# Finer loading of the grouped FFN up-projection weights: the doubled quarter loads and the fourth-quarter accumulation split into separate DMAs with their own semaphores, and the Pool sums reordered

A Trainium2 kernel in raw Bass, reviewed for correctness before it was run.

## The reference

~~~python
import jax, jax.numpy as jnp
from jax import lax
import numpy as np
D_MODEL = 1024
BATCH = 1
SEQ = 512
DEPTH = 1
D_MIX = D_MODEL
D_HG = D_MIX // 2
HG_HEAD_DIM = 128
HG_HEADS = D_HG // HG_HEAD_DIM
D_RG = D_MIX - D_HG
RG_BLOCKS = 8
RG_BLOCK_DIM = D_RG // RG_BLOCKS
RG_CONV_W = 4
RG_CONV_LEFT = RG_CONV_W // 2
RG_C = 8.0
D_FF = 2816
CHUNK = 64
EPS = 1e-6
N_MOD = 9
IN_COLS = 5 * D_HG + 2 * D_RG
kernel_name = "hymba_hgrn2_rglru_macaron_adaln"
def rms_norm(x, gain):
    xf = x.astype(jnp.float32)
    y = xf * lax.rsqrt(jnp.mean(xf * xf, axis=-1, keepdims=True) + EPS)
    return (y * gain.astype(jnp.float32)).astype(x.dtype)
def modulate(h, shift, scale):
    return h * (1 + scale[:, None, :]) + shift[:, None, :]
def swiglu(h, w1, w3, w2):
    return (jax.nn.silu(h @ w1) * (h @ w3)) @ w2
def gla_chunk_scan(q, k, v, log_g):
    B, T, H, dk = q.shape
    dv = v.shape[-1]
    n = T // CHUNK
    def to_chunks(a):
        return a.astype(jnp.float32).reshape(B, n, CHUNK, H, a.shape[-1]).transpose(1, 0, 3, 2, 4)
    qc, kc, vc, gc = to_chunks(q), to_chunks(k), to_chunks(v), to_chunks(log_g)
    mask = jnp.tril(jnp.ones((CHUNK, CHUNK), dtype=bool))[:, :, None]
    def step(S, inp):
        qb, kb, vb, gb = inp
        b = jnp.cumsum(gb, axis=-2)
        b_last = b[..., -1:, :]
        o_inter = jnp.einsum('bhck,bhkv->bhcv', qb * jnp.exp(b), S)
        diff = b[..., :, None, :] - b[..., None, :, :]
        decay = jnp.exp(jnp.where(mask, diff, -jnp.inf))
        scores = jnp.einsum('bhtk,bhsk,bhtsk->bhts', qb, kb, decay)
        o = o_inter + jnp.einsum('bhts,bhsv->bhtv', scores, vb)
        S = (jnp.exp(b_last[..., 0, :])[..., None] * S
             + jnp.einsum('bhck,bhcv->bhkv', kb * jnp.exp(b_last - b), vb))
        return S, o
    S0 = jnp.zeros((B, H, dk, dv), jnp.float32)
    _, o = lax.scan(step, S0, (qc, kc, vc, gc))
    return o.transpose(1, 0, 3, 2, 4).reshape(B, T, H, dv).astype(q.dtype)
def layer_lower_bound(lb_param, layer):
    s = jax.nn.softmax(lb_param.astype(jnp.float32), axis=0)
    return (jnp.cumsum(s, axis=0) - s[0])[layer + 1]
def hgrn2_mixer(q_raw, f_fwd_raw, f_bwd_raw, i_raw, g_raw, lb_fwd, lb_bwd, norm_gain):
    B, T, _ = q_raw.shape
    split = lambda a: a.reshape(B, T, HG_HEADS, HG_HEAD_DIM)
    q = split(jax.nn.silu(q_raw))
    v = split(i_raw)
    def direction(f_raw, lb, reverse):
        f = lb + (1 - lb) * jax.nn.sigmoid(f_raw.astype(jnp.float32))
        k = split((1 - f).astype(q_raw.dtype))
        lg = split(jnp.log(f))
        if reverse:
            return gla_chunk_scan(q[:, ::-1], k[:, ::-1], v[:, ::-1], lg[:, ::-1])[:, ::-1]
        return gla_chunk_scan(q, k, v, lg)
    o = direction(f_fwd_raw, lb_fwd, False) + direction(f_bwd_raw, lb_bwd, True)
    o = rms_norm(o, norm_gain).reshape(B, T, D_HG)
    return o * jax.nn.silu(g_raw)
def centred_dwconv(x, w, b):
    y = lax.conv_general_dilated(
        x, w[:, None, :].astype(x.dtype), window_strides=(1,),
        padding=[(RG_CONV_LEFT, RG_CONV_W - 1 - RG_CONV_LEFT)],
        dimension_numbers=('NWC', 'WIO', 'NWC'), feature_group_count=x.shape[-1])
    return y + b
def rglru_direction(xc, w_a, b_a, w_x, b_x, lam, reverse):
    B, T, _ = xc.shape
    xf = xc.astype(jnp.float32)
    xb = xf.reshape(B, T, RG_BLOCKS, RG_BLOCK_DIM)
    r = jax.nn.sigmoid(jnp.einsum('btnd,nde->btne', xb, w_a.astype(jnp.float32)).reshape(B, T, D_RG)
                       + b_a.astype(jnp.float32))
    i = jax.nn.sigmoid(jnp.einsum('btnd,nde->btne', xb, w_x.astype(jnp.float32)).reshape(B, T, D_RG)
                       + b_x.astype(jnp.float32))
    log_a = -RG_C * r * jax.nn.softplus(-lam.astype(jnp.float32))
    a = jnp.exp(log_a)
    u = jnp.sqrt(-jnp.expm1(2 * log_a)) * (i * xf)
    def combine(e1, e2):
        a1, b1 = e1
        a2, b2 = e2
        return a1 * a2, a2 * b1 + b2
    _, h = lax.associative_scan(combine, (a, u), axis=1, reverse=reverse)
    return h
def rglru_mixer(rx, rgate, conv_w, conv_b,
                wa_f, ba_f, wx_f, bx_f, lam_f, wa_b, ba_b, wx_b, bx_b, lam_b):
    xc = centred_dwconv(rx, conv_w, conv_b)
    h = (rglru_direction(xc, wa_f, ba_f, wx_f, bx_f, lam_f, False)
         + rglru_direction(xc, wa_b, ba_b, wx_b, bx_b, lam_b, True))
    return h.astype(rx.dtype) * jax.nn.gelu(rgate)
def setup_inputs(seed: int = 0) -> dict:
    key = jax.random.key(seed)
    ks = jax.random.split(key, 40)
    f32 = jnp.float32
    nrm = lambda k, shape, fan_in: jax.random.normal(k, shape, f32) * (fan_in ** -0.5)
    gain = lambda k, shape: 1.0 + 0.05 * jax.random.normal(k, shape, f32)
    small = lambda k, shape: 0.01 * jax.random.normal(k, shape, f32)
    def lam_init(k):
        a_c = jax.random.uniform(k, (DEPTH, D_RG), f32, 0.9, 0.999)
        a0 = a_c ** (1.0 / RG_C)
        return jnp.log(a0) - jnp.log1p(-a0)
    return {
        "x": jax.random.normal(ks[0], (BATCH, SEQ, D_MODEL), f32),
        "c": jax.random.normal(ks[1], (BATCH, D_MODEL), f32),
        "w_ada": nrm(ks[2], (DEPTH, D_MODEL, N_MOD * D_MODEL), D_MODEL),
        "b_ada": small(ks[3], (DEPTH, N_MOD * D_MODEL)),
        "ffn1_norm": gain(ks[4], (DEPTH, D_MODEL)),
        "ffn1_w1": nrm(ks[5], (DEPTH, D_MODEL, D_FF), D_MODEL),
        "ffn1_w3": nrm(ks[6], (DEPTH, D_MODEL, D_FF), D_MODEL),
        "ffn1_w2": nrm(ks[7], (DEPTH, D_FF, D_MODEL), D_FF),
        "mix_norm": gain(ks[8], (DEPTH, D_MODEL)),
        "w_in": nrm(ks[9], (DEPTH, D_MODEL, IN_COLS), D_MODEL),
        "hg_lb_fwd": jax.random.normal(ks[10], (DEPTH + 1, D_HG), f32),
        "hg_lb_bwd": jax.random.normal(ks[11], (DEPTH + 1, D_HG), f32),
        "hg_out_norm": gain(ks[12], (DEPTH, HG_HEAD_DIM)),
        "rg_conv_w": nrm(ks[13], (DEPTH, RG_CONV_W, D_RG), RG_CONV_W),
        "rg_conv_b": small(ks[14], (DEPTH, D_RG)),
        "rg_wa_fwd": nrm(ks[15], (DEPTH, RG_BLOCKS, RG_BLOCK_DIM, RG_BLOCK_DIM), RG_BLOCK_DIM),
        "rg_ba_fwd": small(ks[16], (DEPTH, D_RG)),
        "rg_wx_fwd": nrm(ks[17], (DEPTH, RG_BLOCKS, RG_BLOCK_DIM, RG_BLOCK_DIM), RG_BLOCK_DIM),
        "rg_bx_fwd": small(ks[18], (DEPTH, D_RG)),
        "rg_lam_fwd": lam_init(ks[19]),
        "rg_wa_bwd": nrm(ks[20], (DEPTH, RG_BLOCKS, RG_BLOCK_DIM, RG_BLOCK_DIM), RG_BLOCK_DIM),
        "rg_ba_bwd": small(ks[21], (DEPTH, D_RG)),
        "rg_wx_bwd": nrm(ks[22], (DEPTH, RG_BLOCKS, RG_BLOCK_DIM, RG_BLOCK_DIM), RG_BLOCK_DIM),
        "rg_bx_bwd": small(ks[23], (DEPTH, D_RG)),
        "rg_lam_bwd": lam_init(ks[24]),
        "w_out": nrm(ks[25], (DEPTH, D_MIX, D_MODEL), D_MIX),
        "ffn2_norm": gain(ks[26], (DEPTH, D_MODEL)),
        "ffn2_w1": nrm(ks[27], (DEPTH, D_MODEL, D_FF), D_MODEL),
        "ffn2_w3": nrm(ks[28], (DEPTH, D_MODEL, D_FF), D_MODEL),
        "ffn2_w2": nrm(ks[29], (DEPTH, D_FF, D_MODEL), D_FF),
        "final_norm": gain(ks[30], (D_MODEL,)),
    }
def reference(x, c, w_ada, b_ada, ffn1_norm, ffn1_w1, ffn1_w3, ffn1_w2, mix_norm, w_in,
              hg_lb_fwd, hg_lb_bwd, hg_out_norm, rg_conv_w, rg_conv_b,
              rg_wa_fwd, rg_ba_fwd, rg_wx_fwd, rg_bx_fwd, rg_lam_fwd,
              rg_wa_bwd, rg_ba_bwd, rg_wx_bwd, rg_bx_bwd, rg_lam_bwd,
              w_out, ffn2_norm, ffn2_w1, ffn2_w3, ffn2_w2, final_norm):
    split_idx = [D_HG, 2 * D_HG, 3 * D_HG, 4 * D_HG, 5 * D_HG, 5 * D_HG + D_RG]
    for l in range(DEPTH):
        mod = jax.nn.silu(c) @ w_ada[l] + b_ada[l]
        sh1, sc1, g1, sh2, sc2, g2, sh3, sc3, g3 = jnp.split(mod, N_MOD, axis=-1)
        h = modulate(rms_norm(x, ffn1_norm[l]), sh1, sc1)
        x = x + 0.5 * g1[:, None, :] * swiglu(h, ffn1_w1[l], ffn1_w3[l], ffn1_w2[l])
        h = modulate(rms_norm(x, mix_norm[l]), sh2, sc2)
        z = h @ w_in[l]
        q_raw, f_fwd_raw, f_bwd_raw, i_raw, g_raw, rx, rgate = jnp.split(z, split_idx, axis=-1)
        o_hg = hgrn2_mixer(q_raw, f_fwd_raw, f_bwd_raw, i_raw, g_raw,
                           layer_lower_bound(hg_lb_fwd, l), layer_lower_bound(hg_lb_bwd, l),
                           hg_out_norm[l])
        o_rg = rglru_mixer(rx, rgate, rg_conv_w[l], rg_conv_b[l],
                           rg_wa_fwd[l], rg_ba_fwd[l], rg_wx_fwd[l], rg_bx_fwd[l], rg_lam_fwd[l],
                           rg_wa_bwd[l], rg_ba_bwd[l], rg_wx_bwd[l], rg_bx_bwd[l], rg_lam_bwd[l])
        y = jnp.concatenate([o_hg, o_rg], axis=-1) @ w_out[l]
        x = x + g2[:, None, :] * y
        h = modulate(rms_norm(x, ffn2_norm[l]), sh3, sc3)
        x = x + 0.5 * g3[:, None, :] * swiglu(h, ffn2_w1[l], ffn2_w3[l], ffn2_w2[l])
    return rms_norm(x, final_norm)
_drawn_inputs = setup_inputs
def setup_inputs(seed=0):
    import zlib
    import numpy as np
    out = dict(_drawn_inputs(seed))
    spreads = {}
    factors = {'ffn1_norm': 2.912,
     'hg_lb_fwd': 8.0,
     'hg_lb_bwd': 8.0,
     'hg_out_norm': 7.455,
     'rg_conv_b': 4.27,
     'rg_ba_fwd': 64.0,
     'rg_bx_fwd': 44.125,
     'rg_ba_bwd': 64.0,
     'rg_bx_bwd': 38.383,
     'ffn2_norm': 6.084}
    for name, (base, spread) in spreads.items():
        noise = np.random.default_rng([zlib.crc32(name.encode()), seed]).standard_normal(out[name].shape)
        drawn = base * np.exp(spread * noise) if base else spread * noise
        out[name] = __import__('jax').numpy.asarray(drawn.astype(out[name].dtype))
    for name, factor in factors.items():
        out[name] = (out[name] * factor).astype(out[name].dtype)
    return out
~~~

## The kernel before

This version passed the check below.

Parts that the change does not touch are left out, as marked.

~~~python
from contextlib import ExitStack
from itertools import islice
import numpy as np
import concourse.bass as bass
from concourse import mybir
F32 = mybir.dt.float32
F32R = mybir.dt.float32r
U8 = mybir.dt.uint8
ALU = mybir.AluOpType
ACT = mybir.ActivationFunctionType
P = 128
HALF = P // 2
T = 512
HT = T // 2
D = 1024
FF = 2816
KD = D // P
KF = FF // P
TC = T // P
HEADS = 4
RT = 4
N_MOD = 9
EPS = 1e-6
UNIT = KD * P
LINES = 256
PHASE = 128
GAP = LINES // 4
HALF_UNITS = KF // 2
PAIR_UNITS = HALF_UNITS - 4
LEVELS = (64, 32, 16, 8, 4, 2, 1)
PLAIN = 4
U_FFN1 = 0
U_DOWN1 = U_FFN1 + 2 * PLAIN
U_MIX = U_DOWN1 + KF
N_Z = 28
U_OUT = U_MIX + N_Z
U_FFN2 = U_OUT + 8
U_DOWN2 = U_FFN2 + 2 * PLAIN
N_UNITS = U_DOWN2 + KF
DOWN_AT = (U_DOWN1, U_DOWN2)
PAIRS = (KF - PLAIN) // 2
GROUPS = 2 * PAIRS
PRODUCTS = 7
B21, NT3, T1, NT4, T2, B12, B11 = range(PRODUCTS)
Z_UNITS = ([("v", 0), ("v", 1)] + [("rx", i) for i in range(4)] + [("v", 2), ("v", 3)]
# ... lines 46 to 48 left out
EVACS = [sum(w != "v" for w, _ in Z_UNITS[:m + 1]) for m in range(len(Z_UNITS))]
TANH_MIN = -1.0 + 2.0 ** -24
OUT_BLOCKS = ([(k, o) for k in range(6) for o in range(4)] + [(k, o) for k in range(5) for o in (4, 5)]
              + [(k, o) for k in (6, 7) for o in range(4)] + [(k, o) for k in (5, 6, 7) for o in (4, 5)]
              + [(k, o) for o in (6, 7) for k in range(KD)])
Z_COLUMN = {"q": 0, "f": 512, "b": 1024, "v": 1536, "g": 2048, "rx": 2560, "gate": 3072}
BLOCKS = 4
LAST = BLOCKS - 1
COLUMNS = 32
DOWN_ROWS, MIX_ROWS = 40, 8
MODS = ("sc1", "sh1", "g1", "sh2", "sc2", "g2", "sh3", "sc3", "g3")
MOD_AT = {"sh1": 0, "sc1": 1, "g1": 2, "sh2": 3, "sc2": 4, "g2": 5, "sh3": 6, "sc3": 7, "g3": 8}
VEC = {}
# ... lines 62 to 66 left out
N_VEC = _at
def build(nc, xt, wu, ws, wada, c_rows, vecs_in, bd_in, consts_in, out):
    with ExitStack() as ctx:
# ... lines 70 to 78 left out
        def sem(name):
            return ctx.enter_context(nc.semaphore(name))
# ... lines 81 to 133 left out
        lox, off = at("lox", [P, 3, T], F32R, on_line(off, PHASE + 192))
        sraw_a = (sraw_a0, raw[:].rearrange("p u (q n) -> p (u q) n", q=2))
        sraw_b = (sraw_b0, sraw_b1)
        g2_at = on_line(off, PHASE)
# ... lines 138 to 188 left out
        psum = ctx.enter_context(nc.psum_tensor("psum", [P, 8, T], F32))
# ... lines 190 to 208 left out
        V_BANK = (2, 5, 3, 4)
        SQUARES_AT = (0, 8, 18, 26)
        ADDED_AT = (0, 4, 7, 13)
        USED_AT = (0, 3, 7, 8)
        SLOT2 = (0, 1, 2, 3, 2, 3, 1, 3)
        FREED2 = (0, 0, 0, 0, 1, 1, 2, 3)
        ROOTS_AT = (0, 1, 3, 4)
        X_AT = (0, 0, 10, 18)
        def x_at(n, d, hf=0):
            return X_AT[n] + d + 1 + 2 * hf
        def scaled(n, d):
            if n == 2 and d % 3 == 2:
                return csum[:, 0:T]
            return tmp[:, d % (3 if n == 2 else 2), :]
        def tile_at(n, d, hf):
            if n == 1:
                return KD + (d + 5 if d >= 4 else d + 1 + 4 * hf)
            return KD + 12 + d + 1
        vecs_loaded, mix_loaded = sem("vecs_loaded"), sem("mix_loaded")
        x_loaded = [sem(f"x_loaded{i}") for i in range(4)]
        first_loaded = [sem(f"first_loaded{i}") for i in range(4 * BLOCKS)]
        rows_done, rows_copied, rows_added = sem("rows_done"), sem("rows_copied"), sem("rows_added")
        block_summed, block_ready, cs32_zero = sem("block_summed"), sem("block_ready"), sem("cs32_zero")
        late_added = sem("late_added")
        extra_loaded = [sem(f"extra_loaded{i}") for i in range(2)]
        ada_loaded = [sem(f"ada_loaded{i}") for i in range(4)]
        raw_loaded = [sem(f"raw_loaded{i}") for i in range(2)]
        hi_done, lo_done, unit_used = sem("hi_done"), sem("lo_done"), sem("unit_used")
        ones_set, cs_done, small_done = sem("ones_set"), sem("cs_done"), sem("small_done")
        ada_added, mod_ready = sem("ada_added"), sem("mod_ready")
        cols_ready = sem("cols_ready")
        c_loaded, csr_loaded, csr_done = sem("c_loaded"), sem("csr_loaded"), sem("csr_done")
        sq_done, sq_added, sq_used = sem("sq_done"), sem("sq_added"), sem("sq_used")
        rms_done, rinv_done = sem("rms_done"), sem("rinv_done")
        rb_done, htmp_done = sem("rb_done"), sem("htmp_done")
        hhi_done, hlo_done = sem("hhi_done"), sem("hlo_done")
        zq_done, gelu_done = sem("zq_done"), sem("gelu_done")
        silu_done, gate_prod, ghi_done, glo_done = sem("silu_done"), sem("gate_prod"), sem("ghi_done"), sem("glo_done")
        half_done, x_part = sem("half_done"), sem("x_part")
        base_loaded = [sem(f"base_loaded{i}") for i in range(2)]
        third_loaded = [sem(f"third_loaded{i}") for i in range(2)]
        sum_loaded = [sem(f"sum_loaded{i}") for i in range(2)]
        xs_done, shi_done, slo_done, prod_done = sem("xs_done"), sem("shi_done"), sem("slo_done"), sem("prod_done")
        p1_copied, evac_done, silu2_done, g2_done = sem("p1_copied"), sem("evac_done"), sem("silu2_done"), sem("g2_done")
        g2hi_done, g2lo_done = sem("g2hi_done"), sem("g2lo_done")
        h32_done, t32_done, fhi_done, flo_done = sem("h32_done"), sem("t32_done"), sem("fhi_done"), sem("flo_done")
        x_ready, out_ready, stored = sem("x_ready"), sem("out_ready"), sem("stored")
        masks_set = sem("masks_set")
        v_copied, z_evac, rxp_zero = sem("v_copied"), sem("z_evac"), sem("rxp_zero")
        conv_step, xc_ready = sem("conv_step"), sem("xc_ready")
        uhi_done, ulo_done = sem("uhi_done"), sem("ulo_done")
        sh_hi_done, sh_lo_done = sem("sh_hi_done"), sem("sh_lo_done")
        sh_copied, sh_added, first_scaled = sem("sh_copied"), sem("sh_added"), sem("first_scaled")
        rb_copied = sem("rb_copied")
        xsw_loaded = [sem(f"xsw_loaded{i}") for i in range(2)]
        gates_summed, gate_evac, tanh_done, a_done = sem("gates_summed"), sem("gate_evac"), sem("tanh_done"), sem("a_done")
        a2_done, one_a2, root_done = sem("a2_done"), sem("one_a2"), sem("root_done")
        rg_step, rg_scanned = sem("rg_step"), sem("rg_scanned")
        clamped, k_done, ln_done = sem("clamped"), sem("k_done"), sem("ln_done")
        cum_step, cum_ready, tot_ready, etot_done = sem("cum_step"), sem("cum_ready"), sem("tot_ready"), sem("etot_done")
        odd_done = sem("odd_done")
        dif_done, dec_done, qk_done, far_done = sem("dif_done"), sem("dec_done"), sem("qk_done"), sem("far_done")
        scored, blk_copied, blk_masked = sem("scored"), sem("blk_copied"), sem("blk_masked")
        pv_done, osb_done, osq_done, osum_done = sem("pv_done"), sem("osb_done"), sem("osq_done"), sem("osum_done")
        orms_done, orinv_done, orb_done = sem("orms_done"), sem("orinv_done"), sem("orb_done")
        on_step, on_done, yrg_done, yhi_done, y_ready = (sem("on_step"), sem("on_done"), sem("yrg_done"),
                                                         sem("yhi_done"), sem("y_ready"))
        def vec(name, i=0, n=1):
            return vecs[:, VEC[name] + i:VEC[name] + i + n]
        def mod(name, i=0, n=1):
            m = MODS.index(name) * KD + i
            return mods[:, m:m + n]
        SHIFT = ("sh1", "sh2", "sh3")
        STEPS = 4 + len(LEVELS)
        COARSE = (3, 4)
        W = 32
        PHASES, FINE = STEPS - 1, STEPS - 1 - COARSE[-1]
        STEPS_AT = ([[0], [1, 2]] + [[g + 1] for g in range(2, 10)],
                    [[0, 1], [2], [3, 4], [5, 6], [7], [8, 9], [10]])
        QG_COUNT = {z: 1 + sum(w in "qg" for w, _ in Z_UNITS[:m]) for m, z in enumerate(Z_UNITS) if z[0] in "qg"}
        Z_ACT_AT = ((0, 3, 5, 7, 8), (0, 3, 4, 6, 9), (0, 3, 5, 7, 9))
        Z_DVE_AT = ((2, 5, 5, 8, 10), (1, 4, 5, 8, 10), (1, 4, 5, 8, 10))
        def gate_bank(dr, ct):
            return 6 - 4 * (dr and ct % 2)
        def evac_wait(eng, h, s):
            if s <= COARSE[-1]:
                eng.wait_ge(blk_copied, 4 * h + min(s, 3) + 1)
            else:
                eng.wait_ge(blk_masked, (FINE + 1) * h + s - COARSE[-1])
        def quarter(j, s, q):
            if isinstance(j, int):
                return ws[8 * j + 4 * s + q]
            return ws[bass.ds(8 * j + (4 * s + q), 1)].rearrange("a p n -> p (a n)")
        def twice(ap):
            return ap.unsqueeze(1).broadcast_to([P, 2, T])
        def opens(j):
            return isinstance(j, int) and j % PAIRS == 0
        def pair(t, n, j):
# ... lines 307 to 321 left out
        FORM_ORDER = ((T1, 0), (NT3, 3), (T2, 1), (NT4, 2))
        def phase(h, s):
            return PHASES * h + (s if s < 4 else s - 1)
        def score_bank(h, s):
            return bank[4 + phase(h, s) % 2]
        def phase_before(h, s, n):
            p = phase(h, s) - n
            return (p // PHASES, (0, 1, 2, 4, 5, 6, 7, 8, 9, 10)[p % PHASES]) if p >= 0 else None
        def decays(h, e):
            return psum[:, 2:4, :] if 0 < h < 3 and e % 2 else dec[:, e % 2]
        block = ctx.enter_context(nc.Block())
        @block.sync
        def _(sp_):
            sp_.dma_start(vecs[:], vecs_in).then_inc(vecs_loaded, 16)
            sp_.dma_start(ident[:], consts_in[:, 0:P]).then_inc(vecs_loaded, 16)
            for i in range(4):
                n = KD // 4
                sp_.dma_start(x[:, n * i:n * i + n, :], xt[n * P * i:n * P * i + n * P].rearrange("(d p) t -> p d t", p=P)
                              ).then_inc(x_loaded[i], 16)
            for q in range(BLOCKS):
                for i in range(4):
                    n = 4 * q + i
                    sp_.dma_start(early[:, q, 2 * i:2 * i + 2, :].rearrange("p k c -> p (k c)"), wada[n]
                                  ).then_inc(first_loaded[n], 16)
                if q < 2:
                    for u in range(2):
                        sp_.dma_start((raw, raw2)[q][:, u, :], wu[2 * q + u]
                                      ).then_inc((raw_loaded, extra_loaded)[q][u], 16)
                if q == LAST - 1:
                    sp_.dma_start(csr0[:], c_rows).then_inc(c_loaded, 16)
            def unit_pair(j):
                for s in range(2):
                    sp_.wait_ge(lo_done, 2 * j + (s - 1))
                    sp_.dma_start(raw[:, s, :], wu[bass.ds(2 * j + s, 1)].rearrange("a p n -> p (a n)")
                                  ).then_inc(raw_loaded[s], 16)
            def load_group(j, s):
                if not opens(j):
                    sp_.wait_ge(slo_done, 8 * j + (4 * s - 6))
                for i in range(2):
                    sp_.dma_start(sraw_a[s][:, 2 * i:2 * i + 2, :], twice(quarter(j, s, i))).then_inc(base_loaded[s], 16)
                if not opens(j):
                    sp_.wait_ge(slo_done, 8 * j + (4 * s - 4))
                sp_.dma_start(sraw_b[s][:], quarter(j, s, 2)).then_inc(third_loaded[s], 16)
            for n in range(2):
                u_down = DOWN_AT[n]
                with sp_.Fori(2 if n == 0 else U_DOWN1 // 2 + 1, u_down // 2 - 1) as j:
                    unit_pair(j)
                if n == 0:
                    sp_.wait_ge(lo_done, 5)
                load_group(PAIRS * n, 0)
                with sp_.Fori(u_down // 2 - 1, u_down // 2) as j:
                    unit_pair(j)
                sp_.wait_ge(lo_done, u_down)
                load_group(PAIRS * n, 1)
                with sp_.Fori(PAIRS * n + 1, PAIRS * (n + 1)) as j:
                    for s in range(2):
                        load_group(j, s)
                sp_.wait_ge(slo_done, 4 * GROUPS * (n + 1) - 2)
                for u in (u_down, u_down + 1):
                    sp_.dma_start(raw[:, u % 2, :], wu[u]).then_inc(raw_loaded[u % 2], 16)
            with sp_.Fori(U_DOWN2 // 2 + 1, N_UNITS // 2) as j:
                unit_pair(j)
            for hf in range(2):
                for d in range(KD):
                    sp_.wait_ge(out_ready, KD * hf + d + 1)
                    sp_.dma_start(out[d * P:(d + 1) * P, cols(hf)], outt[:, d, cols(hf)]).then_inc(stored, 16)
            sp_.wait_ge(stored, 16 * 2 * KD)
        @block.gpsimd
        def _(pool):
            def add_third_squares():
                for i, (dst, src, behind) in enumerate(((slice(0, 2), slice(2, 4), 4), (0, 1, 4), (2, 3, 6), (0, 2, 6),
                                                        (0, 1, 7), (0, 3, 8))):
                    pool.wait_ge(sq_done, SQUARES_AT[2] + behind)
                    if i:
                        pool.wait_ge(sq_added, ADDED_AT[2] + i)
                    nc.gpsimd.tensor_tensor(sq[:, dst, :], sq[:, dst, :], sq[:, src, :], ALU.add).then_inc(sq_added, 1)
            def add_squares(n, part):
                sq = squares(n)
                if part == 0:
                    pool.wait_ge(sq_done, SQUARES_AT[n] + 4)
                    nc.gpsimd.tensor_tensor(sq[:, 0:2, :], sq[:, 0:2, :], sq[:, 2:4, :], ALU.add).then_inc(sq_added, 1)
                    pool.wait_ge(sq_added, ADDED_AT[n] + 1)
                    nc.gpsimd.tensor_tensor(sq[:, 0, :], sq[:, 0, :], sq[:, 1, :], ALU.add).then_inc(sq_added, 1)
                else:
                    pool.wait_ge(sq_done, SQUARES_AT[n] + 6)
                    nc.gpsimd.tensor_tensor(sq[:, 0, :], sq[:, 0, :], sq[:, 1, :], ALU.add).then_inc(sq_added, 1)
            def add_fourth(j, s):
                pool.wait_ge(base_loaded[s], 32 * j + 32)
                pool.dma_start(sraw_a[s][:, 1:3, :], twice(quarter(j, s, 3)), accum_op=ALU.add
                               ).then_inc(sum_loaded[s], 16)
            def long_sums(j, s):
                if not (opens(j) and s == 0):
                    pool.wait_ge(slo_done, 8 * j + (4 * s - 1))
                pool.wait_ge(sum_loaded[s], 16 * j + 16)
                nc.gpsimd.tensor_tensor(xs[:, 0, :], sraw_a[s][:, 2, :], sraw_a[s][:, 0, :], ALU.add).then_inc(xs_done, 1)
                pool.wait_ge(third_loaded[s], 16 * j + 16)
                pool.wait_ge(xs_done, 4 * j + (2 * s + 1))
                nc.gpsimd.tensor_tensor(xs[:, 1, :], xs[:, 0, :], sraw_b[s][:], ALU.add).then_inc(xs_done, 1)
            def up_sums(n):
                j0 = PAIRS * n
                add_fourth(j0, 0)
                long_sums(j0, 0)
                add_fourth(j0, 1)
                with pool.Fori(j0, j0 + PAIRS - 1) as j:
                    long_sums(j, 1)
                    add_fourth(j + 1, 0)
                    long_sums(j + 1, 0)
                    add_fourth(j + 1, 1)
                long_sums(j0 + PAIRS - 1, 1)
            def load_row(r):
                if r % (DOWN_ROWS + MIX_ROWS) >= 4:
                    pool.wait_ge(ada_added, r - 3)
                pool.dma_start(ada[r % 4][:], wada[16 + r]).then_inc(ada_loaded[r % 4], 16)
            def down_rows(n):
                pool.wait_ge(slo_done, 4 * GROUPS * (n + 1))
                pool.dma_start(csr[:], c_rows).then_inc(csr_loaded, 16)
                first, behind = (0, DOWN_ROWS) if n == 0 else (DOWN_ROWS + MIX_ROWS, 8 * (N_MOD - 2))
                for r in range(first, behind):
                    if r == first + 2:
                        pool.wait_ge(prod_done, PRODUCTS * GROUPS * (n + 1))
                    load_row(r)
                    if r == 28:
                        add_squares(1, 0)
            up_sums(0)
            down_rows(0)
            add_squares(1, 1)
            pool.wait_ge(unit_used, U_MIX)
            pool.wait_ge(sq_used, USED_AT[2])
            pool.dma_start(bd[:], bd_in).then_inc(mix_loaded, 16)
            pool.dma_start(mask_f, consts_in[:, P + T:P + T + 5 * 32]).then_inc(mix_loaded, 16)
            pool.dma_start(resets[:], consts_in[:, P:P + T]).then_inc(mix_loaded, 16)
            def square_a(dr, ct):
                gi = RT * dr + ct
                pool.wait_ge(a_done, gi + 1)
                if gi >= 2:
                    pool.wait_ge(one_a2, gi - 1)
                nc.gpsimd.tensor_tensor(a2[:, ct % 2, :], ra[:, ct, :], ra[:, ct, :], ALU.mult).then_inc(a2_done, 1)
            for r in range(DOWN_ROWS, DOWN_ROWS + MIX_ROWS):
                load_row(r)
            for ct in range(RT):
                square_a(0, ct)
            for ct in range(RT):
                square_a(1, ct)
            add_third_squares()
            up_sums(1)
            down_rows(1)
# ... lines 468 to 470 left out
        def _(act):
            def hi(j, slot):
                act.wait_ge(raw_loaded[slot], 16 if isinstance(j, int) and j == 0 else 16 * j)
                if not (isinstance(j, int) and j == 0):
                    act.wait_ge(unit_used, 2 * j + (slot - 1))
                nc.scalar.activation(whi[:, slot, :], raw[:, slot, :], ACT.Copy).then_inc(hi_done, 1)
# ... lines 477 to 550 left out
            def up_step(n, f, fp, i):
                j = (U_FFN1, U_FFN2)[n] // 2 + 2 * i + fp
                is_early = n == 0 and f < 2
                is_last = f == PLAIN - 1
                if n and f == 0:
                    act.wait_ge(first_scaled, 1)
                    act.wait_ge(sh_added, 1)
                    nc.scalar.activation(silu_of, silu_of, ACT.Silu, bias=sh_sum[:, 0:1]).then_inc(silu_done, 1)
                    hi(j + 2, 0)
                    act.wait_ge(gate_prod, PLAIN + 1)
                    nc.scalar.activation(ghi2[:, f, :], g32_of, ACT.Copy).then_inc(ghi_done, 1)
                    return
                if is_last or n and f == 1:
                    pass
                elif not is_early:
                    hi(j + 1, 0)
                elif f:
                    hi_second(0)
                act.wait_ge(unit_used, 2 * j + 1)
                if n or f:
                    act.wait_ge(gate_prod, f + PLAIN * n)
                nc.scalar.activation(silu_of, bank[fp], ACT.Silu).then_inc(silu_done, 1)
                if is_last:
                    group_upper(PAIRS * n, 0, 0)
                    group_upper(PAIRS * n, 0, 1)
                elif not is_early:
                    hi(j + 1, 1)
                elif f:
                    hi_second(1)
                act.wait_ge(gate_prod, f + (PLAIN * n + 1))
                nc.scalar.activation(ghi2[:, f, :], g32_of, ACT.Copy).then_inc(ghi_done, 1)
            def group_upper(j, s, part):
                if opens(j) and s == 0:
                    if part < 2:
                        act.wait_ge(unit_used, DOWN_AT[j // PAIRS] - 1 + part)
                else:
                    act.wait_ge(prod_done, 14 * j + (7 * s - (5, 3, 1, 0)[part]))
                if part == 3:
                    act.wait_ge(third_loaded[s], 16 * j + 16)
                if part < 2:
                    act.wait_ge(sum_loaded[s], 16 * j + 16)
                    src, dst = sraw_a[s][:, 2 * part:2 * part + 2, :], hi4[:, part]
                elif part == 2:
                    act.wait_ge(xs_done, 4 * j + (2 * s + 2))
                    src, dst = xs[:], hix[:, 0:2, :]
                else:
                    src, dst = sraw_b[s][:], hix[:, 2, :]
                nc.scalar.activation(dst, src, ACT.Copy).then_inc(shi_done, 1)
            def first_copy(j, s):
                act.wait_ge(prod_done, 14 * j + (7 * s + 1))
                if not opens(j):
                    act.wait_ge(evac_done, 8 * j + (4 * s - 7))
                nc.scalar.activation(p1c[:, s, :], sum_bank(0, s), ACT.Copy).then_inc(p1_copied, 1)
            def group_silu(j):
                act.wait_ge(prod_done, 14 * j + 7)
                if opens(j):
                    act.wait_ge(gate_prod, PLAIN * (j // PAIRS + 1))
                else:
                    act.wait_ge(g2_done, 2 * j)
                nc.scalar.activation(silu2[:, 0:HT], sum_bank(6, 0), ACT.Silu).then_inc(silu2_done, 1)
                act.wait_ge(evac_done, 8 * j + 4)
                nc.scalar.activation(silu2[:, HT:2 * T], csum[:, HT:2 * T], ACT.Silu).then_inc(silu2_done, 1)
            def g2_upper(n, i):
                j = PAIRS * n + i
                act.wait_ge(g2_done, 2 * j + 2)
                act.wait_ge(prod_done, PRODUCTS * (GROUPS * (n + 1) - 1) + min(i // 2 + 2, 5))
                nc.scalar.activation(pair(ghi2, n, j), pair(g2, n, j), ACT.Copy).then_inc(g2hi_done, 1)
            def form_upper(n, i):
                f, t = FORM_ORDER[i]
                act.wait_ge(t32_done, 4 * n + i + 1)
                nc.scalar.activation(forms[:, f - 1, 0, :], t32[:, t, :], ACT.Copy).then_inc(fhi_done, 1)
            def group_phase(j, s, last=False):
                first_copy(j, s)
                if last:
                    n = j // PAIRS
                    act.wait_ge(prod_done, PRODUCTS * (GROUPS * (n + 1) - 1) + 2)
                    hi_u(DOWN_AT[n])
                    act.wait_ge(prod_done, PRODUCTS * (GROUPS * (n + 1) - 1) + 4)
# ... lines 629 to 636 left out
            def ffn_up(n):
                j0 = PAIRS * n
                for f in range(PLAIN):
                    up_step(n, f, f % 2, f // 2)
                    if 0 < f < 3:
                        form_upper(n, 2 * f - 2)
                        form_upper(n, 2 * f - 1)
                group_upper(j0, 0, 2)
                group_upper(j0, 0, 3)
                nc.scalar.preload_act_table(ACT.Silu)
                group_phase(j0, 0)
                group_phase(j0, 1)
                with act.Fori(j0 + 1, j0 + PAIRS - 1) as j:
                    group_phase(j, 0)
                    group_phase(j, 1)
                group_phase(j0 + PAIRS - 1, 0)
                group_phase(j0 + PAIRS - 1, 1, last=True)
            def ffn_down(n):
                norm = (1, 3)[n]
                u0 = DOWN_AT[n]
                nc.scalar.preload_act_table(ACT.Sqrt)
                for half in range(2):
                    u = u0 + HALF_UNITS * half
                    if not half:
                        for i in range(HALF_UNITS):
                            if i < PAIRS:
# ... lines 663 to 716 left out
            def z_post(m):
# ... lines 718 to 726 left out
                if what == "rx":
                    nc.scalar.activation(rxp[:, i, 2:2 + T], src, ACT.Copy).then_inc(z_evac, 1)
                elif what == "g":
                    nc.scalar.activation(sg[:, i, :], src, ACT.Tanh, scale=0.5).then_inc(z_evac, 1)
                elif what == "gate":
                    act.wait_ge(rg_scanned, RT + i + 1)
                    nc.scalar.activation(gg[:, i, :], src, ACT.Copy).then_inc(z_evac, 1)
# ... lines 734 to 781 left out
            def decay(h, e):
                if 2 <= e < 8:
                    act.wait_ge(qk_done, 10 * h + e - 1)
                elif h:
                    act.wait_ge(qk_done, 10 * (h - 1) + 8)
                if e == 0:
# ... lines 788 to 791 left out
                    nc.scalar.activation(decays(h, 0), cum[:, h % 2], ACT.Exp).then_inc(dec_done, 1)
                elif e == 8:
                    act.wait_ge(scored, STEPS * h + 8)
                    nc.scalar.activation(qk[:, 0, :, 1:T:2], w3[:, h % 2, 1:3, 1:T:2], ACT.Copy, scale=-1.0).then_inc(odd_done, 1)
                elif e == 1:
                    for lane in range(2):
                        for c in range(TC):
# ... lines 799 to 957 left out
        def _(dve):
# ... lines 959 to 1032 left out
            def h_scaled(n, d, hf=0):
# ... lines 1034 to 1036 left out
                if n == 2 and d >= 3:
                    dve.wait_ge(hlo_done, tile_at(n, d - 3, 0))
                    dve.wait_ge(h32_done, KD + d - 2)
                elif n != 2 and d >= 2:
                    dve.wait_ge(hlo_done, tile_at(n, d - 2, 1 if d >= 4 else hf))
                by = scale[:, KD * n + d:KD * n + d + 1]
                if n == 2:
                    nc.vector.scalar_tensor_tensor(scaled(n, d), x[:, d, :], by, rb(n), ALU.mult, ALU.mult
                                                   ).then_inc(htmp_done, 1)
                elif d >= 4:
                    two = [t.rearrange("p (h t) -> p h t", h=2) for t in (tmp[:, d % 2, :], x[:, d, :])]
                    nc.vector.scalar_tensor_tensor(two[0], two[1], by, psum[:, 6:8, 0:HT], ALU.mult, ALU.mult
# ... lines 1049 to 1089 left out
            def up_step(n, f, fp, i):
# ... lines 1091 to 1110 left out
                if is_last:
                    group_lower(PAIRS * n, 0, 0)
                elif n and f == 1:
                    pass
                elif after_first:
                    lo(j + 1, 0)
                dve.wait_ge(unit_used, 2 * j + 2)
# ... lines 1118 to 1121 left out
                if is_last:
                    group_lower(PAIRS * n, 0, 1)
                elif after_first:
                    lo(j + 1, 1)
                dve.wait_ge(ghi_done, f + (PLAIN * n + 1))
# ... lines 1127 to 1186 left out
            def group_lower(j, s, part):
# ... lines 1188 to 1190 left out
                if part < 2:
                    src, up, dst = sraw_a[s][:, 2 * part:2 * part + 2, :], hi4[:, part], lo4[:, part]
                elif part == 2:
                    src, up, dst = xs[:], hix[:, 0:2, :], lox[:, 0:2, :]
                else:
                    src, up, dst = sraw_b[s][:], hix[:, 2, :], lox[:, 2, :]
                nc.vector.tensor_tensor(dst, src, up, ALU.subtract).then_inc(slo_done, 1)
            def middle_sums(j, s):
                dve.wait_ge(prod_done, 14 * j + (7 * s + 5))
                dve.wait_ge(p1_copied, 2 * j + (s + 1))
                if not (opens(j) and s == 0):
                    dve.wait_ge(evac_done, 8 * j + 4 * s)
                nc.vector.tensor_tensor(u2[:], sum_bank(4, s), p1c[:, s, :], ALU.subtract).then_inc(evac_done, 1)
# ... lines 1204 to 1206 left out
            def last_sums(j, s):
                dve.wait_ge(prod_done, 14 * j + (7 * s + 6))
                dve.wait_ge(evac_done, 8 * j + (4 * s + 2))
                if s:
                    dve.wait_ge(silu2_done, 2 * j + 2)
                elif opens(j):
                    dve.wait_ge(glo_done, PLAIN * (j // PAIRS + 1))
                else:
# ... lines 1215 to 1269 left out
            def ffn_up(n):
                j0 = PAIRS * n
                for f in range(PLAIN):
                    up_step(n, f, f % 2, f // 2)
# ... lines 1274 to 1277 left out
                    if f == 2:
                        for i in range(4):
                            form_lower(n, i)
                group_lower(j0, 0, 2)
                group_lower(j0, 0, 3)
                group_phase(n, j0, 0)
                group_phase(n, j0, 1)
                with dve.Fori(j0 + 1, j0 + PAIRS - 1) as j:
                    group_phase(n, j, 0)
                    group_phase(n, j, 1)
                group_phase(n, j0 + PAIRS - 1, 0)
                group_phase(n, j0 + PAIRS - 1, 1, last=True)
            nc.vector.memset(ones[:], 1.0).then_inc(ones_set, 1)
            nc.vector.memset(epst[:], EPS).then_inc(ones_set, 1)
# ... lines 1292 to 1428 left out
            def differences(h, e):
                if e >= 4:
                    dve.wait_ge(dec_done, 8 * h + e - 1)
                elif h:
                    dve.wait_ge(dec_done, 8 * h)
                c5 = cum[:, h % 2].rearrange("p l (n two w) -> p l n two w", two=2, w=LEVELS[e - 2])
# ... lines 1435 to 1438 left out
            def decayed(h, e):
                p = h % 2
                if e in (0, 1) and h:
                    dve.wait_ge(scored, STEPS * (h - 1) + 10 + e)
                elif e in (2, 3):
                    dve.wait_ge(scored, STEPS * h + 3)
                elif e >= 4:
                    dve.wait_ge(scored, STEPS * h + e)
                if e < 8:
                    dve.wait_ge(dec_done, 8 * h + e + 1)
                if e < 2:
# ... lines 1450 to 1452 left out
                    nc.vector.tensor_tensor(qk[:, e], decays(h, e), w3[:, p, 1 - e:3 - e, :], ALU.mult).then_inc(qk_done, 1)
                elif e < 8:
                    hw = LEVELS[e - 2]
                    q5 = qk[:, e % 2].rearrange("p l (n two w) -> p l n two w", two=2, w=hw)
# ... lines 1457 to 1459 left out
                    nc.vector.tensor_tensor(q5[:, ::-1, :, 0, :], d5[:, :, :, 0, :], w5[:, 0:2, :, 0, :],
                                            ALU.mult).then_inc(qk_done, 1)
                elif e == 8:
                    kf, q_, kb = (w3[:, p, i, :] for i in range(3))
                    nc.vector.scalar_tensor_tensor(qk[:, 0, 1, 0:T:2], kf[:, 1:T:2], 1.0, kf[:, 0:T:2], ALU.subtract, ALU.mult)
# ... lines 1465 to 1659 left out
        def _(pe):
# ... lines 1661 to 1665 left out
            def up_step(n, f, fp, i):
# ... lines 1667 to 1686 left out
                if n and f == 1:
                    for t in range(KD + 4):
                        for s, k in ((0, t), (1, t - 4)):
                            if not 0 <= k < KD:
                                continue
                            if k == 0:
# ... lines 1693 to 1699 left out
                for s in range(2):
                    pe.wait_ge(lo_done, 2 * j + (s + 1))
                    if not (isinstance(f, int) and f < 2) or n:
                        pe.wait_ge((silu_done, gate_prod)[s], f + (PLAIN * n - 1))
                    for k in range(KD):
# ... lines 1705 to 1716 left out
            def product(j, s, i):
                first = opens(j)
                if i == 0:
                    if not first:
                        pe.wait_ge((silu2_done, g2_done)[s], 2 * j - 1)
                    elif s:
                        pe.wait_ge(gate_prod, PLAIN * (j // PAIRS + 1))
                    pe.wait_ge(slo_done, 8 * j + (4 * s + 1))
                if i == 1:
                    if not first:
                        pe.wait_ge(evac_done, 8 * j + (4 * s - 4))
                    elif s == 0:
                        pe.wait_ge(flo_done, 4 * (j // PAIRS + 1))
                if i in (2, 4, 6):
                    pe.wait_ge(slo_done, 8 * j + (4 * s + i // 2 + 1))
                if i == 4 and first and s == 0:
                    pe.wait_ge(gate_prod, PLAIN * (j // PAIRS + 1))
                elif i == 4:
                    pe.wait_ge(evac_done, 8 * j + (4 * s - 3))
                if i == 6:
# ... lines 1737 to 1970 left out
            def scores(h, s):
                before = phase_before(h, s, 2)
                if s in COARSE[1:]:
                    pass
                elif before is None:
                    pe.wait_ge(v_copied, TC)
                else:
                    evac_wait(pe, *before)
                dst = score_bank(h, s)
                QF, KB, KF_, QB = qk[:, 0, 0, :], qk[:, 0, 1, :], qk[:, 1, 0, :], qk[:, 1, 1, :]
                def c(a, i):
                    return a[:, i * P:(i + 1) * P]
                if s == 0:
                    pe.wait_ge(qk_done, 10 * h + 2)
                    pairs = [(c(KF_, 0), c(QF, 1)), (c(KB, 1), c(QB, 0)), (c(KF_, 2), c(QF, 3)), (c(KB, 3), c(QB, 2))]
                elif s == 1:
                    pe.wait_ge(far_done, h + 1)
                    pairs = [(k, q) for k in (far[:, 1, :], c(KF_, 1)) for q in (c(QF, 2), far[:, 0, :])]
                elif s == 2:
                    pairs = [(k, q) for k in (c(KB, 2), far[:, 3, :]) for q in (far[:, 2, :], c(QB, 1))]
                else:
# ... lines 1992 to 2062 left out
            for r in range(HEADS):
                first = zi[("q", r + 1)] if r < 3 else None
                for g, steps in enumerate(STEPS_AT[r == 3]):
                    if r < 3:
                        z_half(first + g // 2, g % 2)
                    elif g:
                        out_blocks(4 * (g - 1), 4 * g)
                    if (r, g) in ((1, 0), (2, 0), (3, 0)):
# ... lines 2071 to 2157 left out
def kernel(**inputs):
# ... lines 2159 to 2162 left out
    aps = [nc.dram_tensor(n, a.shape, mybir.dt.from_np(a.dtype), kind="ExternalInput").ap() for n, a in arrays.items()]
    out = nc.dram_tensor("out", (D, T), F32, kind="ExternalOutput").ap()
# ... lines 2165 to 2168 left out
~~~

## The change

Each weight group keeps q0, q0+q3, q1+q3 and q1 in four slots of `sraw_a[s]`. The change splits the paired loads so that slot 1 can be reloaded as soon as its only reader, part 0 of the split, is done, and its q3 accumulation can start before the other slots arrive. The single accumulating DMA over slots 1 and 2 becomes `add_to_second` and `add_to_third`, counted by `sum_loaded` and the new `other_loaded`. On Pool the long sums are cut into `first_sum` and `second_sum`.

~~~diff
--- before.py
+++ after.py
@@ -245,10 +245,12 @@
         zq_done, gelu_done = sem("zq_done"), sem("gelu_done")
         silu_done, gate_prod, ghi_done, glo_done = sem("silu_done"), sem("gate_prod"), sem("ghi_done"), sem("glo_done")
         half_done, x_part = sem("half_done"), sem("x_part")
         base_loaded = [sem(f"base_loaded{i}") for i in range(2)]
+        second_loaded = [sem(f"second_loaded{i}") for i in range(2)]
         third_loaded = [sem(f"third_loaded{i}") for i in range(2)]
         sum_loaded = [sem(f"sum_loaded{i}") for i in range(2)]
+        other_loaded = [sem(f"other_loaded{i}") for i in range(2)]
         xs_done, shi_done, slo_done, prod_done = sem("xs_done"), sem("shi_done"), sem("slo_done"), sem("prod_done")
         p1_copied, evac_done, silu2_done, g2_done = sem("p1_copied"), sem("evac_done"), sem("silu2_done"), sem("g2_done")
         g2hi_done, g2lo_done = sem("g2hi_done"), sem("g2lo_done")
         h32_done, t32_done, fhi_done, flo_done = sem("h32_done"), sem("t32_done"), sem("fhi_done"), sem("flo_done")
@@ -355,11 +357,14 @@
                     sp_.dma_start(raw[:, s, :], wu[bass.ds(2 * j + s, 1)].rearrange("a p n -> p (a n)")
                                   ).then_inc(raw_loaded[s], 16)
             def load_group(j, s):
                 if not opens(j):
+                    sp_.wait_ge(slo_done, 8 * j + (4 * s - 7))
+                sp_.dma_start(sraw_a[s][:, 1, :], quarter(j, s, 0)).then_inc(second_loaded[s], 16)
+                if not opens(j):
                     sp_.wait_ge(slo_done, 8 * j + (4 * s - 6))
-                for i in range(2):
-                    sp_.dma_start(sraw_a[s][:, 2 * i:2 * i + 2, :], twice(quarter(j, s, i))).then_inc(base_loaded[s], 16)
+                sp_.dma_start(sraw_a[s][:, 2:4, :], twice(quarter(j, s, 1))).then_inc(base_loaded[s], 16)
+                sp_.dma_start(sraw_a[s][:, 0, :], quarter(j, s, 0)).then_inc(base_loaded[s], 16)
                 if not opens(j):
                     sp_.wait_ge(slo_done, 8 * j + (4 * s - 4))
                 sp_.dma_start(sraw_b[s][:], quarter(j, s, 2)).then_inc(third_loaded[s], 16)
             for n in range(2):
@@ -404,31 +409,40 @@
                     nc.gpsimd.tensor_tensor(sq[:, 0, :], sq[:, 0, :], sq[:, 1, :], ALU.add).then_inc(sq_added, 1)
                 else:
                     pool.wait_ge(sq_done, SQUARES_AT[n] + 6)
                     nc.gpsimd.tensor_tensor(sq[:, 0, :], sq[:, 0, :], sq[:, 1, :], ALU.add).then_inc(sq_added, 1)
-            def add_fourth(j, s):
+            def add_to_second(j, s):
+                pool.wait_ge(second_loaded[s], 16 * j + 16)
+                pool.dma_start(sraw_a[s][:, 1, :], quarter(j, s, 3), accum_op=ALU.add).then_inc(sum_loaded[s], 16)
+            def add_to_third(j, s):
                 pool.wait_ge(base_loaded[s], 32 * j + 32)
-                pool.dma_start(sraw_a[s][:, 1:3, :], twice(quarter(j, s, 3)), accum_op=ALU.add
-                               ).then_inc(sum_loaded[s], 16)
-            def long_sums(j, s):
+                pool.dma_start(sraw_a[s][:, 2, :], quarter(j, s, 3), accum_op=ALU.add).then_inc(other_loaded[s], 16)
+            def first_sum(j, s):
                 if not (opens(j) and s == 0):
                     pool.wait_ge(slo_done, 8 * j + (4 * s - 1))
-                pool.wait_ge(sum_loaded[s], 16 * j + 16)
+                pool.wait_ge(other_loaded[s], 16 * j + 16)
                 nc.gpsimd.tensor_tensor(xs[:, 0, :], sraw_a[s][:, 2, :], sraw_a[s][:, 0, :], ALU.add).then_inc(xs_done, 1)
+            def second_sum(j, s):
                 pool.wait_ge(third_loaded[s], 16 * j + 16)
                 pool.wait_ge(xs_done, 4 * j + (2 * s + 1))
                 nc.gpsimd.tensor_tensor(xs[:, 1, :], xs[:, 0, :], sraw_b[s][:], ALU.add).then_inc(xs_done, 1)
             def up_sums(n):
                 j0 = PAIRS * n
-                add_fourth(j0, 0)
-                long_sums(j0, 0)
-                add_fourth(j0, 1)
+                add_to_second(j0, 0)
+                add_to_third(j0, 0)
+                add_to_second(j0, 1)
+                first_sum(j0, 0)
+                second_sum(j0, 0)
+                add_to_third(j0, 1)
                 with pool.Fori(j0, j0 + PAIRS - 1) as j:
-                    long_sums(j, 1)
-                    add_fourth(j + 1, 0)
-                    long_sums(j + 1, 0)
-                    add_fourth(j + 1, 1)
-                long_sums(j0 + PAIRS - 1, 1)
+                    add_to_second(j + 1, 0)
+                    first_sum(j, 1)
+                    second_sum(j, 1)
+                    add_to_second(j + 1, 1)
+                    first_sum(j + 1, 0)
+                    second_sum(j + 1, 0)
+                first_sum(j0 + PAIRS - 1, 1)
+                second_sum(j0 + PAIRS - 1, 1)
             def load_row(r):
                 if r % (DOWN_ROWS + MIX_ROWS) >= 4:
                     pool.wait_ge(ada_added, r - 3)
                 pool.dma_start(ada[r % 4][:], wada[16 + r]).then_inc(ada_loaded[r % 4], 16)
@@ -586,10 +600,14 @@
                 else:
                     act.wait_ge(prod_done, 14 * j + (7 * s - (5, 3, 1, 0)[part]))
                 if part == 3:
                     act.wait_ge(third_loaded[s], 16 * j + 16)
+                if part == 0:
+                    act.wait_ge(sum_loaded[s], 16 * j + 16)
+                    act.wait_ge(base_loaded[s], 32 * j + 32)
+                elif part == 1:
+                    act.wait_ge(other_loaded[s], 16 * j + 16)
                 if part < 2:
-                    act.wait_ge(sum_loaded[s], 16 * j + 16)
                     src, dst = sraw_a[s][:, 2 * part:2 * part + 2, :], hi4[:, part]
                 elif part == 2:
                     act.wait_ge(xs_done, 4 * j + (2 * s + 2))
                     src, dst = xs[:], hix[:, 0:2, :]
~~~

## The check

The check is the build for the chip, then a run in the instruction-level simulator with its race detector on. The run must end, and the outputs must be finite and agree with the reference within bounds. The ways it can end:

A. it passes
B. a data race: two accesses to the same memory (SBUF, PSUM or DRAM) that nothing orders, a PSUM bank conflict among them
C. a semaphore race: a wait that different increments can meet, or an increment or clear that is not ordered with a wait and can change what the wait sees
D. deadlock or hang: instructions wait on each other for ever, whether the build finds the cycle, the simulator stops, or the run times out
E. NaN or inf turns up in an output or on the way
F. wrong values: finite, but they differ from the reference by more than the check allows
G. a read of memory that was never written or still holds another tile's data, or an access out of bounds
H. the build refuses the kernel: no space, an operand or instruction that the hardware rules do not allow, or a check of the builder such as low-precision accumulation
I. the chip stops the program with an error

## The review, before the run

**Slot contents.** Slots 0 and 1 get quarter 0, and slots 2 and 3 get quarter 1 through `twice`. Quarter 3 is to be added to slot 1 (`add_to_second`) and to slot 2 (`add_to_third`). This is the same layout as before.

**Early reload of slot 1.** Its only readers are upper and lower part 0, because `first_sum` reads slots 2 and 0. Group g=2j+s reuses the slot of group g-2, whose part 0 brings `slo_done` to 4(g-2)+1 = 8j+4s-7. That is exactly the new wait, so it is safe. The accumulation into slot 1 is ordered before that reload through `sum_loaded`, ACT part 0 and then `slo_done`.

**Slots 2, 3 and 0.** They reload behind `8 * j + (4 * s - 6)`, the same bound as before. The read of slots 0 and 2 by `first_sum` is ordered no worse than in the version that passed. The wait lines of `group_lower` are not shown.

**Load counts.** `base_loaded[s]` still gets two DMAs, 32 per group, and both waits ask for 32j+32, the full sum. `second_loaded[s]` gets 16 per group and is waited at 16j+16. ACT part 0 waits for `sum_loaded` and `base_loaded`, which covers slots 0 and 1. Part 1 waits for `other_loaded`, which follows `base_loaded` and covers slots 2 and 3.

**Prologue order on Pool.** `add_to_second(j0, 1)` now precedes `first_sum(j0, 0)`. It needs `load_group(j0, 1)`, which needs `lo_done >= u_down`. Those lower halves come in the plain up-steps, and ACT needs `xs_done` only in `group_upper(j0, 0, 2)` after them. No cycle is visible here.

**Shapes and semaphore number.** `sraw_a[s][:, 1, :]` against `quarter(...)` matches the `sraw_b` load. The four new semaphores bring the kernel to roughly 145. The accumulating DMAs stay on Pool, as the Trainium skill's page "DMA: Bandwidth & Descriptors" requires.

**Increments of `other_loaded` (least trust).** Only `add_to_third` increments it. The calls are `add_to_third(j0, 0)` and `add_to_third(j0, 1)`, both in front of the `Fori`. The loop body holds `add_to_second(j + 1, 0)`, `first_sum(j, 1)`, `second_sum(j, 1)`, `add_to_second(j + 1, 1)`, `first_sum(j + 1, 0)` and `second_sum(j + 1, 0)`. No `add_to_third(j + 1, ...)` is among them. The old loop had `add_fourth` for both slots of j+1, which served slots 1 and 2 together. The function is local to the Pool block, and the diff calls it nowhere else.

With numbers for n=0:
- After the prologue `other_loaded[0]` and `other_loaded[1]` are each headed for 16.
- On the first trip, j=0, `first_sum(0, 1)` wants `other_loaded[1] >= 16` and passes.
- `add_to_second(1, 1)` needs `slo_done >= 5`, which group (0,1) can supply.
- `first_sum(1, 0)` wants `other_loaded[0] >= 32`. The value is 16 and nothing can raise it, so Pool stops.
- On ACT, `group_upper(1, 0, 1)` also waits for `other_loaded[0] >= 32` and stops. Group (1,0) gets neither `shi_done` for part 1 nor `slo_done` of 10.
- PE then stops at product 2 of that group, which waits for `slo_done >= 8 + 2`. DVE and SP stop behind it.

The missing addition would also make slot 2 wrong, holding q1 without q3, but no consumer gets past the wait to use it. Everything up to that point looks ordered, so no earlier race is expected.

Chances: A 1%, B 2%, C 1%, D 94%, E 0.5%, F 0.5%, G 0.5%, H 0.5%, I 0%.

Forecast: D

## The result

The version deadlocked.

~~~text
DeadlockException: Deadlock detected!
simulate(): machine quiescent with 42 timeline(s) still parked — deadlock:
  core 0 I-2456: parked on SemWait { wait: SyncWait { sync_type: semaphore, id: 177, ant_name: Some("shi_done"), wait_mode: sem_ge_imm, wait_value: Some(10), wait_reg: None }, receive_overhead_ns: 11 }
  core 0 I-4671: parked on DeviceAcquire { device: Engine { engine: PE, component: WAIT_STAGE }, role: OTHER, parts: DeviceParts { mask: 65535, mode: 0 } }
  core 0 I-4671: parked on SemWait { wait: SyncWait { sync_type: semaphore, id: 178, ant_name: Some("slo_done"), wait_mode: sem_ge_reg, wait_value: None, wait_reg: Some("PE_tmp_4668") }, receive_overhead_ns: 29 }
  core 0 I-4672: parked on DeviceAcquire { device: Engine { engine: PE, component: WAIT_STAGE }, role: OTHER, parts: DeviceParts { mask: 65535, mode: 0 } }
  core 0 I-4673: parked on DeviceAcquire { device: Engine { engine: PE, component: WAIT_STAGE }, role: OTHER, parts: DeviceParts { mask: 65535, mode: 0 } }
  core 0 I-4674: parked on DeviceAcquire { device: Engine { engine: PE, component: WAIT_STAGE }, role: OTHER, parts: DeviceParts { mask: 65535, mode: 0 } }
  core 0 I-4675: parked on DeviceAcquire { device: Engine { engine: PE, component: WAIT_STAGE }, role: OTHER, parts: DeviceParts { mask: 65535, mode: 0 } }
  core 0 I-4676: parked on DeviceAcquire { device: Engine { engine: PE, component: WAIT_STAGE }, role: OTHER, parts: DeviceParts { mask: 65535, mode: 0 } }
  core 0 I-4677: parked on DeviceAcquire { device: Engine { engine: PE, component: WAIT_STAGE }, role: OTHER, parts: DeviceParts { mask: 65535, mode: 0 } }
  core 0 I-4678: parked on DeviceAcquire { device: Engine { engine: PE, component: WAIT_STAGE }, role: OTHER, parts: DeviceParts { mask: 65535, mode: 0 } }
  core 0 I-4686: parked on DeviceAcquire { device: Engine { engine: PE, component: WAIT_STAGE }, role: OTHER, parts: DeviceParts { m
~~~

## The repair

A later version passed the same check. Against the failing version:

~~~diff
--- before.py
+++ after.py
@@ -409,19 +409,22 @@
                     nc.gpsimd.tensor_tensor(sq[:, 0, :], sq[:, 0, :], sq[:, 1, :], ALU.add).then_inc(sq_added, 1)
                 else:
                     pool.wait_ge(sq_done, SQUARES_AT[n] + 6)
                     nc.gpsimd.tensor_tensor(sq[:, 0, :], sq[:, 0, :], sq[:, 1, :], ALU.add).then_inc(sq_added, 1)
             def add_to_second(j, s):
                 pool.wait_ge(second_loaded[s], 16 * j + 16)
                 pool.dma_start(sraw_a[s][:, 1, :], quarter(j, s, 3), accum_op=ALU.add).then_inc(sum_loaded[s], 16)
             def add_to_third(j, s):
                 pool.wait_ge(base_loaded[s], 32 * j + 32)
-                pool.dma_start(sraw_a[s][:, 2, :], quarter(j, s, 3), accum_op=ALU.add).then_inc(other_loaded[s], 16)
+                rows = ws.rearrange("a p n -> (a p) n")
+                first = (4 * s + 3) * P
+                src = rows[8 * P * j + first:8 * P * j + first + P] if isinstance(j, int) else rows[bass.ds(8 * P * j + first, P)]
+                pool.dma_start(sraw_a[s][:, 2, :], src, accum_op=ALU.add).then_inc(other_loaded[s], 16)
             def first_sum(j, s):
                 if not (opens(j) and s == 0):
                     pool.wait_ge(slo_done, 8 * j + (4 * s - 1))
                 pool.wait_ge(other_loaded[s], 16 * j + 16)
                 nc.gpsimd.tensor_tensor(xs[:, 0, :], sraw_a[s][:, 2, :], sraw_a[s][:, 0, :], ALU.add).then_inc(xs_done, 1)
             def second_sum(j, s):
                 pool.wait_ge(third_loaded[s], 16 * j + 16)
                 pool.wait_ge(xs_done, 4 * j + (2 * s + 1))
                 nc.gpsimd.tensor_tensor(xs[:, 1, :], xs[:, 0, :], sraw_b[s][:], ALU.add).then_inc(xs_done, 1)
@@ -431,21 +434,23 @@
                 add_to_third(j0, 0)
                 add_to_second(j0, 1)
                 first_sum(j0, 0)
                 second_sum(j0, 0)
                 add_to_third(j0, 1)
                 with pool.Fori(j0, j0 + PAIRS - 1) as j:
                     add_to_second(j + 1, 0)
                     first_sum(j, 1)
                     second_sum(j, 1)
+                    add_to_third(j + 1, 0)
                     add_to_second(j + 1, 1)
                     first_sum(j + 1, 0)
                     second_sum(j + 1, 0)
+                    add_to_third(j + 1, 1)
                 first_sum(j0 + PAIRS - 1, 1)
                 second_sum(j0 + PAIRS - 1, 1)
             def load_row(r):
                 if r % (DOWN_ROWS + MIX_ROWS) >= 4:
                     pool.wait_ge(ada_added, r - 3)
                 pool.dma_start(ada[r % 4][:], wada[16 + r]).then_inc(ada_loaded[r % 4], 16)
             def down_rows(n):
                 pool.wait_ge(slo_done, 4 * GROUPS * (n + 1))
                 pool.dma_start(csr[:], c_rows).then_inc(csr_loaded, 16)
~~~

## Which parts matter

Each of these was run through the same check:

- only the part of the repair at lines 418 to 418 (from `pool.dma_start(sraw_a[s][:, 2, :], quarter(j, s, 3), accum_op=ALU.add)`) of the failing version: deadlocked, as before
- only the part of the repair at lines 440 to 440 (from `add_to_second(j + 1, 1)`) of the failing version: deadlocked, as before
- only the part of the repair at lines 443 to 443 (from `first_sum(j0 + PAIRS - 1, 1)`) of the failing version: deadlocked, as before
- the repair without its part at lines 418 to 418 (from `pool.dma_start(sraw_a[s][:, 2, :], quarter(j, s, 3), accum_op=ALU.add)`) of the failing version: passed the check
- the repair without its part at lines 440 to 440 (from `add_to_second(j + 1, 1)`) of the failing version: deadlocked, as before
- the repair without its part at lines 443 to 443 (from `first_sum(j0 + PAIRS - 1, 1)`) of the failing version: deadlocked, as before

## Why

**The fault.** `add_fourth(j, s)` was one accumulating DMA that added quarter 3 to slots 1 and 2 of `sraw_a[s]` and raised `sum_loaded[s]`. The change split it into `add_to_second`, which raises `sum_loaded[s]`, and `add_to_third`, which raises `other_loaded[s]`. The old loop body called `add_fourth(j + 1, 0)` and `add_fourth(j + 1, 1)`. The new body calls `add_to_second` for both but `add_to_third` for neither. Its only calls are `add_to_third(j0, 0)` and `add_to_third(j0, 1)`, before the `Fori`.

**Counts.** For n=0, j0 is 0, and `other_loaded[0]` and `other_loaded[1]` each end at 16. Pool's code order on the first trip, j=0, is:

1. `add_to_second(1, 0)`
2. `first_sum(0, 1)`, which wants `other_loaded[1]` at 16 and passes
3. `second_sum(0, 1)`
4. `add_to_second(1, 1)`
5. `first_sum(1, 0)`, which wants `other_loaded[0]` at 16·1+16 = 32

Step 5 waits for an increment that no line before it issues. Pool is in order, so nothing after it can supply one either. This is no cycle of two engines: the increment for group (1,0) is issued nowhere, and the next one on `other_loaded[0]`, from `add_to_third(9, 0)` in `up_sums(1)`, stands behind this wait on Pool itself.

**From there to the message.** ACT's `group_upper(1, 0, 1)` waits for the same 32. Each group gives four `shi_done` increments, so groups (0,0) and (0,1) bring 8, part 0 of group (1,0) brings 9, and part 1 would bring 10. The printed wait is `shi_done` with `wait_value: Some(10)`, which fits the lower half of that part on DVE. `slo_done` then stays at 9. PE's product 2 of group (1,0) waits for 8·1+2 = 10. That fits I-4671, parked on `slo_done` through a PE register.

**The repair.** Two lines cure it: `add_to_third(j + 1, 0)` after `second_sum(j, 1)`, and `add_to_third(j + 1, 1)` after `second_sum(j + 1, 0)`. With `PAIRS` = 9 the loop makes eight trips, so each slot gets 1+8 = 9 increments per FFN, one for each of its groups. In the second FFN the first wait on `other_loaded[0]` is 16·9+16 = 160, which is the nine earlier increments plus that prologue's one.

The runs show that both lines are needed: leaving out either still deadlocks, and so does either one alone. By the code, without the second line the first unmet Pool wait is `first_sum(1, 1)` on the second trip, j=1, which wants `other_loaded[1]` at 32. The two calls also perform the addition of quarter 3 to slot 2, so the data is made right and the check is not merely silenced.

The rewritten source in `add_to_third`, with `rows` and `first`, plays no part. It addresses the same rows as `quarter(j, s, 3)`; alone it deadlocks, and the repair without it passes.

**Not settled.** The printed text is cut off and shows no wait on `other_loaded`. It does not name the engine of I-2456 or give the value in PE's register. The lines of `group_lower` that hold its waits are left out. Those links rest on the counts.

## On a chip

A chip would hang as well, because Pool and ACT wait for `other_loaded[0]` to reach 32, and the next instruction that would raise it stands on Pool behind Pool's own wait. This rests on the code and on the Trainium skill's page "Debugging Trainium Hangs", which names unsatisfiable semaphore waits as a usual cause of hangs and describes the execution timeout that ends them.

## The review in hindsight

The review was right, and the deciding step was to list every call that can raise `other_loaded` and set that list against the loop body: "No `add_to_third(j + 1, ...)` is among them." The first unmet wait followed with its numbers, 16 against 32, at `first_sum(1, 0)` on trip j=0. It also foresaw PE stopping at `slo_done` 10, which fits the PE line of the message.

One detail is loose. "DVE and SP stop behind it" puts DVE behind PE, while the `shi_done` wait for 10 fits DVE standing directly behind ACT's missing part 1. It does not touch the forecast. The figure "roughly 145" for the semaphores is given without its count, but the printed declarations, the four new ones included, do come to 145.

## What to carry to other kernels

When one operation with one semaphore is split into two, write down every call of the old one in prologue, loop body and epilogue, and find both halves at each place. Then count increments per trip against the wait formula at the first trip beyond the prologue, for each slot separately. Here each slot needed its own call, and either call alone still deadlocked. A wait of 16·j+16 needs one increment of 16 for every j, so a producer called only before the loop leaves unmet the first wait beyond the increments of the prologue.
